# Re-partitioning the input-projection pool's large buffers, with a streamed preparation path for the later token blocks and a new interleave of projection and gating steps

A Trainium2 kernel in Tile, reviewed for correctness before it was run.

## The reference

~~~python
import jax, jax.numpy as jnp
from jax import lax
import numpy as np
D_MODEL = 1024
BATCH = 1
SEQ = 2048
DEPTH = 1
MIX_WIDTH = D_MODEL
HEAD_DIM = 64
ATTN_WIDTH = MIX_WIDTH // 2
ATTN_HEADS = ATTN_WIDTH // HEAD_DIM
SGU_WIDTH = MIX_WIDTH - ATTN_WIDTH
SGU_GROUP_DIM = 64
SGU_GROUPS = SGU_WIDTH // SGU_GROUP_DIM
SGU_CHUNK = 128
DILATED_PATTERNS = ((128, 1), (512, 4), (2048, 16))
BLOCK_Q = 128
ROPE_THETA = 500000.0
ROT_DIM = HEAD_DIM // 4
ROT_HALF = ROT_DIM // 2
D_FF = ((8 * D_MODEL // 3 + 255) // 256) * 256
IN_PROJ_WIDTH = 3 * ATTN_WIDTH + 2 * SGU_WIDTH
RMS_EPS = 1e-6
LN_EPS = 1e-5
kernel_name = "hymba_dilated_attn_gmlp_sandwich_block"
def rms_norm(x, gain):
    xf = x.astype(jnp.float32)
    y = xf * lax.rsqrt(jnp.mean(xf * xf, axis=-1, keepdims=True) + RMS_EPS)
    return (y * gain.astype(jnp.float32)).astype(x.dtype)
def layer_norm(x, gain, bias):
    xf = x.astype(jnp.float32)
    mu = jnp.mean(xf, axis=-1, keepdims=True)
    xc = xf - mu
    y = xc * lax.rsqrt(jnp.mean(xc * xc, axis=-1, keepdims=True) + LN_EPS)
    return (y * gain.astype(jnp.float32) + bias.astype(jnp.float32)).astype(x.dtype)
def partial_rotary(x, positions):
    inv_freq = ROPE_THETA ** (-jnp.arange(0, ROT_DIM, 2, dtype=jnp.float32) / ROT_DIM)
    ang = positions.astype(jnp.float32)[:, :, None, None] * inv_freq
    cos, sin = jnp.cos(ang), jnp.sin(ang)
    xf = x.astype(jnp.float32)
    x1 = xf[..., :ROT_HALF]
    x2 = xf[..., ROT_HALF:ROT_DIM]
    out = jnp.concatenate([x1 * cos - x2 * sin, x2 * cos + x1 * sin, xf[..., ROT_DIM:]], axis=-1)
    return out.astype(x.dtype)
def dilated_window_attention(q, k, v, window, dilation):
    B, H, S, Dh = q.shape
    L = S // dilation
    W = window // dilation
    nblk = -(-L // BLOCK_Q)
    Lp = nblk * BLOCK_Q
    def strided(t):
        return t.reshape(B, H, L, dilation, Dh).transpose(0, 1, 3, 2, 4)
    qs, ks, vs = strided(q), strided(k), strided(v)
    qs = jnp.pad(qs, ((0, 0), (0, 0), (0, 0), (0, Lp - L), (0, 0)))
    kv_pad = ((0, 0), (0, 0), (0, 0), (W, Lp - L), (0, 0))
    kp = jnp.pad(ks, kv_pad)
    vp = jnp.pad(vs, kv_pad)
    blk = jnp.arange(nblk)[:, None]
    col = jnp.arange(BLOCK_Q + W)[None, :]
    idx = blk * BLOCK_Q + col
    kb = kp[:, :, :, idx]
    vb = vp[:, :, :, idx]
    qb = qs.reshape(B, H, dilation, nblk, BLOCK_Q, Dh)
    scale = 1.0 / np.sqrt(HEAD_DIM)
    s = jnp.einsum('bhrnqd,bhrnkd->bhrnqk', qb, kb,
                   preferred_element_type=jnp.float32) * scale
    row = jnp.arange(BLOCK_Q)[:, None]
    dist = row + W - jnp.arange(BLOCK_Q + W)[None, :]
    key_pos = jnp.arange(nblk)[:, None, None] * BLOCK_Q + jnp.arange(BLOCK_Q + W)[None, None, :] - W
    mask = (dist >= 0)[None] & (dist <= W)[None] & (key_pos >= 0)
    s = jnp.where(mask, s, jnp.finfo(jnp.float32).min)
    m = jnp.max(s, axis=-1, keepdims=True)
    p = jnp.exp(s - m)
    denom = jnp.sum(p, axis=-1, keepdims=True)
    o = jnp.einsum('bhrnqk,bhrnkd->bhrnqd', p, vb.astype(jnp.float32)) / denom
    lse = (m + jnp.log(denom))[..., 0]
    o = o.reshape(B, H, dilation, Lp, Dh)[:, :, :, :L]
    lse = lse.reshape(B, H, dilation, Lp)[:, :, :, :L]
    o = o.transpose(0, 1, 3, 2, 4).reshape(B, H, S, Dh)
    lse = lse.transpose(0, 1, 3, 2).reshape(B, H, S)
    return o, lse
def dilated_mixture_attention(q, k, v):
    outs, lses = [], []
    for window, dilation in DILATED_PATTERNS:
        o, lse = dilated_window_attention(q, k, v, window, dilation)
        outs.append(o)
        lses.append(lse)
    wts = jax.nn.softmax(jnp.stack(lses, axis=0), axis=0)
    o = jnp.sum(wts[..., None] * jnp.stack(outs, axis=0), axis=0)
    return o.astype(q.dtype)
def spatial_gating(u, v, ln_gain, ln_bias, w_spatial, b_spatial):
    B, S, _ = u.shape
    u = jax.nn.gelu(u, approximate=False)
    v = layer_norm(jax.nn.gelu(v, approximate=False), ln_gain, ln_bias)
    vc = v.reshape(B, S // SGU_CHUNK, SGU_CHUNK, SGU_GROUPS, SGU_GROUP_DIM)
    causal = jnp.tril(jnp.ones((SGU_CHUNK, SGU_CHUNK), dtype=bool))
    w = jnp.where(causal[None], w_spatial, 0.0).astype(v.dtype)
    mixed = jnp.einsum('gij,bnjgc->bnigc', w, vc) + b_spatial.T[:, :, None].astype(v.dtype)
    return u * mixed.reshape(B, S, SGU_WIDTH)
def setup_inputs(seed: int = 0) -> dict:
    key = jax.random.key(seed)
    ks = jax.random.split(key, 20)
    f32 = jnp.float32
    def nrm(k, shape, scale):
        return jax.random.normal(k, shape, f32) * scale
    def gain(k, width):
        return 1.0 + 0.05 * jax.random.normal(k, (DEPTH, width), f32)
    x = jax.random.normal(ks[0], (BATCH, SEQ, D_MODEL), f32)
    offsets = jax.random.randint(ks[1], (BATCH, 1), 0, 4096, dtype=jnp.int32)
    positions = (jnp.arange(SEQ, dtype=jnp.int32)[None, :] + offsets).astype(jnp.int32)
    return {
        "x": x,
        "positions": positions,
        "pre_mix_norm": gain(ks[2], D_MODEL),
        "w_in": nrm(ks[3], (DEPTH, D_MODEL, IN_PROJ_WIDTH), D_MODEL ** -0.5),
        "sgu_ln_gain": gain(ks[4], SGU_WIDTH),
        "sgu_ln_bias": nrm(ks[5], (DEPTH, SGU_WIDTH), 0.02),
        "sgu_w_spatial": nrm(ks[6], (DEPTH, SGU_GROUPS, SGU_CHUNK, SGU_CHUNK), 0.5 * SGU_CHUNK ** -0.5),
        "sgu_b_spatial": 1.0 + nrm(ks[7], (DEPTH, SGU_GROUPS, SGU_CHUNK), 0.1),
        "attn_out_norm": gain(ks[8], ATTN_WIDTH),
        "sgu_out_norm": gain(ks[9], SGU_WIDTH),
        "w_out": nrm(ks[10], (DEPTH, MIX_WIDTH, D_MODEL), MIX_WIDTH ** -0.5),
        "post_mix_norm": gain(ks[11], D_MODEL),
        "pre_ffn_norm": gain(ks[12], D_MODEL),
        "w_gate": nrm(ks[13], (DEPTH, D_MODEL, D_FF), D_MODEL ** -0.5),
        "w_up": nrm(ks[14], (DEPTH, D_MODEL, D_FF), D_MODEL ** -0.5),
        "w_down": nrm(ks[15], (DEPTH, D_FF, D_MODEL), D_FF ** -0.5),
        "post_ffn_norm": gain(ks[16], D_MODEL),
    }
def reference(x, positions, pre_mix_norm, w_in, sgu_ln_gain, sgu_ln_bias, sgu_w_spatial,
              sgu_b_spatial, attn_out_norm, sgu_out_norm, w_out, post_mix_norm,
              pre_ffn_norm, w_gate, w_up, w_down, post_ffn_norm):
    B, S, _ = x.shape
    for l in range(DEPTH):
        h = rms_norm(x, pre_mix_norm[l])
        proj = h @ w_in[l]
        q, k, v_a, u, v_s = jnp.split(
            proj, [ATTN_WIDTH, 2 * ATTN_WIDTH, 3 * ATTN_WIDTH, 3 * ATTN_WIDTH + SGU_WIDTH], axis=-1)
        q = partial_rotary(q.reshape(B, S, ATTN_HEADS, HEAD_DIM), positions).transpose(0, 2, 1, 3)
        k = partial_rotary(k.reshape(B, S, ATTN_HEADS, HEAD_DIM), positions).transpose(0, 2, 1, 3)
        v_a = v_a.reshape(B, S, ATTN_HEADS, HEAD_DIM).transpose(0, 2, 1, 3)
        attn = dilated_mixture_attention(q, k, v_a)
        attn = attn.transpose(0, 2, 1, 3).reshape(B, S, ATTN_WIDTH)
        sgu = spatial_gating(u, v_s, sgu_ln_gain[l], sgu_ln_bias[l],
                             sgu_w_spatial[l], sgu_b_spatial[l])
        mixed = jnp.concatenate([rms_norm(attn, attn_out_norm[l]),
                                 rms_norm(sgu, sgu_out_norm[l])], axis=-1)
        y = mixed @ w_out[l]
        x = x + rms_norm(y, post_mix_norm[l])
        h = rms_norm(x, pre_ffn_norm[l])
        f = (jax.nn.silu(h @ w_gate[l]) * (h @ w_up[l])) @ w_down[l]
        x = x + rms_norm(f, post_ffn_norm[l])
    return x
_drawn_inputs = setup_inputs
def setup_inputs(seed=0):
    import zlib
    import numpy as np
    out = dict(_drawn_inputs(seed))
    spreads = {}
    factors = {'sgu_ln_gain': 6.077, 'sgu_ln_bias': 32.533}
    for name, (base, spread) in spreads.items():
        noise = np.random.default_rng([zlib.crc32(name.encode()), seed]).standard_normal(out[name].shape)
        drawn = base * np.exp(spread * noise) if base else spread * noise
        out[name] = __import__('jax').numpy.asarray(drawn.astype(out[name].dtype))
    for name, factor in factors.items():
        out[name] = (out[name] * factor).astype(out[name].dtype)
    return out
~~~

## The kernel before

This version passed the check below.

Parts that the change does not touch are left out, as marked.

~~~python
from contextlib import ExitStack
from itertools import islice
import numpy as np
import concourse.bass as bass
import concourse.tile as tile
from concourse import mybir
from concourse.masks import make_identity
F32 = mybir.dt.float32
F32R = mybir.dt.float32r
I32 = mybir.dt.int32
AF = mybir.ActivationFunctionType
ALU = mybir.AluOpType
PSUM = bass.MemoryType.PSUM
DRAM = bass.MemoryType.DRAM
P = 128
SEQ = 2048
DM = 1024
NM = 4
TB = 512
NH = 8
HD = 64
DFF = 2816
NFF = DFF // P
NG = NFF // 2
PROD = (1, 2, 5, 6, 3, 7, 4)
KT = DM // P
NEG = -1.0e30
RMS_EPS = 1e-6
LN_EPS = 1e-5
PI = float(np.float32(3.1415925))
# ... lines 31 to 57 left out
W_RAW = 3
HP_W = 1000
HP_E = 1000
HP_Q = 200
HP_O = 100
HP_P = -20
WARM = 24
W_KEPT = 10
SU_AT = 1
T_BUF = 5
HEAD_AT = 8
PV_LAG = 1
GATE_LAG = 1
PV_BUF = 3
R1 = 1.2
R2 = 1.1
W_SPL = 4
ST_AT = 10
F_RAW = 4
F_SUM = 6
F_OUT = 8
F_CMB = 4
# ... lines 80 to 82 left out
C_TRIL = 1152
C_FREQ = 1280
C_W = 1281
class Body:
    def __init__(self, tc, ctx, t):
        self.tc, self.nc, self.ctx, self.t = tc, tc.nc, ctx, t
        self.const = ctx.enter_context(tc.tile_pool(name="const", bufs=1))
        self.dram = ctx.enter_context(tc.tile_pool(name="scr", bufs=1, space=DRAM))
        self.early = ExitStack()
        self.psd = self.early.enter_context(tc.tile_pool(name="psd", bufs=4, space=PSUM, side="right"))
        self.psq = self.early.enter_context(tc.tile_pool(name="psq", bufs=2, space=PSUM))
        self.psv = self.early.enter_context(tc.tile_pool(name="psv", bufs=2, space=PSUM))
        self.tiny = ctx.enter_context(tc.tile_pool(name="tiny", bufs=1))
        self.wp = ctx.enter_context(tc.tile_pool(name="wp", bufs=1))
        self.wr = self.early.enter_context(tc.tile_pool(name="wr", bufs=1))
        d = self.dram
        self.kT = [[d.tile([512, TB], F32, name=f"kT{m}_{s}") for s in range(2)] for m in range(NM)]
        self.qT = [[d.tile([512, TB], F32, name=f"qT{m}_{s}") for s in range(2)] for m in range(NM)]
        self.vD = [d.tile([NH, TB, P], F32, name=f"vD{m}") for m in range(NM)]
        self.wc = [[d.tile([P, 512], F32, name=f"wc{c}_{k}") for k in range(KT)] for c in range(5)]
# ... lines 103 to 107 left out
        self.fD = [d.tile([NFF, P, TB], F32, name=f"fD{m}") for m in range(2)]
        self.fS = [[d.tile([P, TB], F32, name=f"fS{i}_{g}") for g in range(NG)] for i in range(8)]
        self.tS = [[d.tile([P, TB], F32, name=f"tS{i}_{g}") for g in range(NG)] for i in range(8)]
        self.rR = [d.tile([TB], F32, name=f"rR{m}") for m in range(NM)]
        self.aT = [d.tile([4, P, TB], F32, name=f"aT{m}") for m in range(NM)]
        self.sT = [d.tile([4, P, TB], F32, name=f"sT{m}") for m in range(NM)]
        self.x1 = [d.tile([TB, DM], F32, name=f"x1_{m}") for m in range(NM)]
        self.hD = d.tile([KT, 2, P, TB], F32, name="hD")
        self.rA = [d.tile([2 * TB], F32, name=f"rA{x}") for x in range(2)]
    def dma(self, out, in_):
# ... lines 118 to 121 left out
        self.nc.sync.dma_start(out, in_)
    def put(self, out, in_):
        if out.dtype == F32R:
            out = out.bitcast(F32)
# ... lines 126 to 128 left out
    def rstd(self, ss, n, inv_n, eps, name, parts=P):
        v = self.nc.vector
        a = self.tiny.tile([parts, n], F32, name=name + "_a", tag="rs_a", bufs=2, padded_shape=[P, 32])
        y = self.tiny.tile([parts, n], F32, name=name + "_y", tag="rs_y", bufs=5, padded_shape=[P, 32])
        w = self.tiny.tile([parts, n], F32, name=name + "_w", tag="rs_w", bufs=2, padded_shape=[P, 32])
# ... lines 134 to 141 left out
    def wtile(self, src, perm=False, shape=None, save=None, pool=None, bufs=None):
        nc = self.nc
        pool, bufs = (pool, bufs) if pool else (self.wp, W_SPL)
        raw = self.wr.tile([P, 512], F32, name="w_raw", tag="w_raw", bufs=W_RAW)
        hi = pool.tile([P, 512], F32R, name="w_hi", tag="w_hi", bufs=bufs)
        lo = pool.tile([P, 512], F32R, name="w_lo", tag="w_lo", bufs=bufs)
# ... lines 148 to 161 left out
    def wcached(self, src, saved, perm):
        raw = self.wr.tile([P, 512], F32, name="w_raw", tag="w_raw", bufs=W_RAW)
        hi = self.wp.tile([P, 512], F32R, name="w_hi", tag="w_hi", bufs=W_SPL)
        lo = self.wp.tile([P, 512], F32R, name="w_lo", tag="w_lo", bufs=W_SPL)
# ... lines 166 to 174 left out
    def group(self, nk, load, mms, evac, tail=2):
        nc = self.nc
        banks = [self.psd.tile([P, 512], F32, name="d", tag="d") for _ in range(4)]
# ... lines 178 to 194 left out
    def setup(self, pool):
        nc = self.nc
        c = self.const
        self.ident = c.tile([P, P], F32, name="ident")
        make_identity(nc, self.ident)
        self.su_pool = pool
    def setup_gains(self):
        nc, t, c, pool = self.nc, self.t, self.const, self.su_pool
        self.gT = c.tile([P, 40], F32, name="gT")
        gl = pool.tile([40, P], F32, name="gl")
# ... lines 205 to 208 left out
        ps = self.psq.tile([P, 512], F32, name="qk", tag="qk")
        nc.tensor.transpose(ps[:, 0:32], gl[0:32], self.ident[0:32, 0:32])
        nc.scalar.copy(self.gT[:, 0:32], ps[:, 0:32])
    def consts(self, pool):
        self.cs0 = pool.tile([P, C_W - C_TRIL], F32, name="cs0")
        self.dma(self.cs0, self.t["consts"][:, C_TRIL:C_W])
    def trig(self, pool):
        nc, t, v = self.nc, self.t, self.nc.vector
        pi = pool.tile([P, P], I32, name="pos_i")
        for i in range(8):
            self.dma(pi[16 * i:16 * i + 16], t["positions"].rearrange("o (g t) -> (o g) t", t=P))
        a = pool.tile([P, P], F32, name="ang")
        k = pool.tile([P, P], F32, name="ang_k")
# ... lines 222 to 232 left out
        s = pool.tile([P, P], F32, name="sin_t")
        c = pool.tile([P, P], F32, name="cos_t")
        nc.scalar.activation(s, a, AF.Sin)
        nc.scalar.activation(c, k, AF.Sin)
        self.cosD = self.dram.tile([8, SEQ], F32, name="cosD")
        self.sinD = self.dram.tile([8, SEQ], F32, name="sinD")
        for src, dst in ((s, self.sinD), (c, self.cosD)):
            self.dma(dst.rearrange("i (g t) -> (i g) t", t=P), src)
    def spatial(self, pool):
        nc = self.nc
        w = pool.tile([P, 8, P], F32, name="wsp")
        self.dma(w, self.t["sgu_w_spatial"][0].rearrange("g i j -> i g j"))
        tril = self.cs0[:, 0:P]
        nc.vector.tensor_tensor(w, w, tril.unsqueeze(1).broadcast_to([P, 8, P]), ALU.mult)
        wsh = pool.tile([P, 8, P], F32R, name="wsh")
        wsl = pool.tile([P, 8, P], F32R, name="wsl")
        for half in range(2):
            ps = self.psq.tile([P, 512], F32, name="qk", tag="qk")
            for g in range(4):
                nc.tensor.transpose(ps[:, g * P:(g + 1) * P], w[:, 4 * half + g, :], self.ident)
            h = wsh[:, 4 * half:4 * half + 4, :].rearrange("p g i -> p (g i)")
            lo = wsl[:, 4 * half:4 * half + 4, :].rearrange("p g i -> p (g i)")
            nc.scalar.copy(h, ps)
            nc.vector.tensor_tensor(lo, ps, h.bitcast(F32), ALU.subtract)
        self.wsD = self.dram.tile([P, 2, 8, P], F32, name="wsD")
        self.dma(self.wsD[:, 0], wsh)
        self.dma(self.wsD[:, 1], wsl)
    def prep(self, src, pool, tag, gcol, hi, lo, r=None, first=False):
        nc = self.nc
        def load(n):
            xs[n] = pool.tile([P, 4, 512], F32, name="xs", tag=tag[0], bufs=tag[1])
            for j in range(4):
                self.dma(xs[n][:, j, :], src[j * P:(j + 1) * P, 512 * n:512 * n + 512])
                yield
        xs = [None, None]
        if r is None:
            ss = self.tiny.tile([P, 2, 4], F32, name="ss", tag="ss", bufs=4)
            if first:
                drain(load(0), load(1))
                self.setup_gains()
            for n in range(2):
                if not first:
                    yield from load(n)
                for j in range(4):
                    nc.scalar.activation(self.junk, xs[n][:, j, :], AF.Square, accum_out=ss[:, n, j:j + 1])
            if first:
                ps = self.psq.tile([P, 512], F32, name="qk", tag="qk")
                for i in range(WARM):
                    nc.tensor.transpose(ps[:, (i % 4) * P:(i % 4 + 1) * P], xs[1][:, i % 4, 0:P], self.ident)
            nc.vector.tensor_tensor(ss[:, 0, :], ss[:, 0, :], ss[:, 1, :], ALU.add)
            r = self.rstd(ss[:, 0, :], 4, 1.0 / DM, RMS_EPS, "nr")
        for n in range(2):
            if xs[n] is None:
                yield from load(n)
            for j in range(4):
                nc.scalar.activation(xs[n][:, j, :], xs[n][:, j, :], AF.Copy, scale=r[:, j:j + 1])
            for kt in range(4 * n, 4 * n + 4):
                ps = self.psq.tile([P, 512], F32, name="qk", tag="qk")
                c = (kt % 4) * P
                for j in range(4):
                    nc.tensor.transpose(ps[:, j * P:(j + 1) * P], xs[n][:, j, c:c + P], self.ident)
                g = self.gT[:, gcol + kt:gcol + kt + 1]
                nc.scalar.activation(hi[kt], ps, AF.Copy, scale=g)
                nc.vector.scalar_tensor_tensor(lo[kt], ps, g, hi[kt].bitcast(F32), ALU.mult, ALU.subtract)
                yield
    def stats(self, m, pool):
        nc = self.nc
        ss = self.tiny.tile([P, 2, 4], F32, name="ss", tag="ss", bufs=4)
        for n in range(2):
            for j in range(4):
                xr = pool.tile([P, 512], F32, name="xst", tag="xst", bufs=2)
                self.dma(xr, self.t["x"][0, m * TB + j * P:m * TB + (j + 1) * P, 512 * n:512 * n + 512])
                nc.scalar.activation(self.junk, xr, AF.Square, accum_out=ss[:, n, j:j + 1])
                yield
        nc.vector.tensor_tensor(ss[:, 0, :], ss[:, 0, :], ss[:, 1, :], ALU.add)
        r = self.rstd(ss[:, 0, :], 4, 1.0 / DM, RMS_EPS, "nr")
        self.r0[m] = self.tiny.tile([P, 4], F32, name="r0", tag="r0", bufs=2)
        nc.vector.tensor_copy(self.r0[m], r)
    def ip_load(self, c):
        first, self.seen[c] = not self.seen[c], True
        w_in = self.t["w_in"][0].rearrange("(k p) c -> k p c", p=P)
        if not first:
            return lambda k: self.wcached(w_in[k, :, c * 512:(c + 1) * 512], self.wc[c][k], c < 2)
        return lambda k: self.wtile(w_in[k, :, c * 512:(c + 1) * 512], save=self.wc[c][k])
    def ip_load2(self, c, pool):
        self.seen[c] = True
        w_in = self.t["w_in"][0].rearrange("(k p) c -> k p c", p=P)
        kept = {}
        def load(k):
            kept[k] = self.wtile(w_in[k, :, c * 512:(c + 1) * 512], perm=c < 2, pool=pool, bufs=W_KEPT)
            return kept[k]
        def again(k):
            self.dma(self.wc[c][k], kept[k][1])
            return kept.pop(k)
        return load, again
    def ip_tiles(self, m, pool):
        self.h[m] = [[pool.tile([P, TB], F32R, name=n, tag=n, bufs=KT) for _ in range(KT)] for n in ("hh", "hl")]
        return self.h[m]
    def ip_start(self, m, pool, first=False):
        hh, hl = self.ip_tiles(m, pool)
        yield from self.prep(self.t["x"][0, m * TB:(m + 1) * TB], self.ip, ("big", 4), 0, hh, hl, self.r0[m], first)
    def ip_keep(self, m):
        for k in range(KT):
            for i in range(2):
                self.dma(self.hD[k, i], self.h[m][i][k])
                yield
    def ip_again(self, m):
        h = self.ip_tiles(m, self.ip)
        for k in range(KT):
            for i in range(2):
                self.put(h[i][k], self.hD[k, i])
            yield
    def tok(self, m):
        hh, hl = self.h[m]
        def mms(k, w, b):
            s = slice(b * P, (b + 1) * P)
            return ((hh[k][:, s], w[0]), (hh[k][:, s], w[1]), (hl[k][:, s], w[0]))
        return mms
    def feat(self, m):
        hh, hl = self.h[m]
        def mms(k, w, b):
            s = slice(b * P, (b + 1) * P)
            return ((w[0][:, s], hh[k]), (w[0][:, s], hl[k]), (w[1][:, s], hh[k]))
        return mms
    def rotary(self, m, pool, tabs, n=1):
        rows = slice(m * TB, (m + 1) * TB)
        cs = pool.tile([P, TB], F32, name="cs", tag="cs", bufs=n)
        sn = pool.tile([P, TB], F32, name="sn", tag="sn", bufs=n)
# ... lines 361 to 364 left out
    def ip_kq(self, m, sec, load, tabs):
        nc, pool, v = self.nc, self.ip, self.nc.vector
        scr = (self.qT, self.kT)[sec][m]
        def evac(b, ps):
            cs, sn = tabs[m]
            oh = pool.tile([P, TB], F32R, name="io", tag="io", bufs=4)
            ol = pool.tile([P, TB], F32R, name="io", tag="io", bufs=4)
            ohv, olv, src = self.s4(oh), self.s4(ol), self.i4(ps)
            if b == 0:
                u = pool.tile([P, TB], F32, name="rot", tag="io", bufs=4)
                w = pool.tile([P, TB], F32, name="rot", tag="io", bufs=4)
# ... lines 376 to 385 left out
    def ip_v(self, m, load):
        nc, pool, v = self.nc, self.ip, self.nc.vector
        def evac(b, ps):
            pv = ps.rearrange("p (h e d) -> p h e d", h=4, e=2)
            for e in range(2):
                vo = pool.tile([P, 4, 2, HD], F32R, name="io", tag="io", bufs=4)
                nc.scalar.copy(vo[:, :, e, :], pv[:, :, e, :])
                v.tensor_tensor(vo[:, :, 1 - e, :], pv[:, :, e, :], vo[:, :, e, :].bitcast(F32), ALU.subtract)
                self.dma(self.vD[m][e::2, b * P:(b + 1) * P, :].rearrange("h p d -> p h d"),
                         vo.rearrange("p h s d -> p h (s d)"))
        yield from self.group(KT, load, self.tok(m), evac)
    def ip_qkv(self, m):
        tabs = {}
        self.rotary(m, self.ip, tabs)
        yield from self.ip_kq(m, 1, self.ip_load(1), tabs)
        yield from self.ip_kq(m, 0, self.ip_load(0), tabs)
        yield from self.ip_v(m, self.ip_load(2))
    def ip_su(self, m):
        nc, pool, v = self.nc, self.ip, self.nc.vector
        lng = pool.tile([P, 512], F32, name="lng", tag="cs", bufs=1)
        lnb = pool.tile([P, 512], F32, name="lnb", tag="sn", bufs=1)
        self.dma(lng, self.t["sgu_ln_gain"][0].partition_broadcast(P))
        self.dma(lnb, self.t["sgu_ln_bias"][0].partition_broadcast(P))
        part = self.su[m] = {}
        vs = [None] * 4
        st = self.tiny.tile([P, 4, 3], F32, name="st", tag="st", bufs=2)
        def evac_s(b, ps):
            vs[b] = pool.tile([P, 512], F32, name="vs", tag="io", bufs=4)
            nc.scalar.activation(vs[b], ps, AF.Gelu, accum_out=st[:, b, 0:1])
            v.tensor_scalar(st[:, b, 1:2], st[:, b, 0:1], -1.0 / 512, None, ALU.mult)
            nc.scalar.activation(self.junk, vs[b], AF.Square, bias=st[:, b, 1:2], accum_out=st[:, b, 2:3])
            if b < 3:
                return
            r = self.rstd(st[:, :, 2], 4, 1.0 / 512, LN_EPS, "ln")
            vh, vl = (pool.tile([P, 4, 512], F32R, name=n, tag="big", bufs=4) for n in ("vh", "vl"))
            part["vh"], part["vl"] = vh, vl
            for j in range(4):
                v.scalar_tensor_tensor(vs[j], vs[j], st[:, j, 1:2], lng, ALU.add, ALU.mult)
                v.scalar_tensor_tensor(vs[j], vs[j], r[:, j:j + 1], lnb, ALU.mult, ALU.add)
                nc.scalar.copy(vh[:, j, :], vs[j])
                v.tensor_tensor(vl[:, j, :], vs[j], vh[:, j, :].bitcast(F32), ALU.subtract)
        yield from self.group(KT, self.ip_load(4), self.tok(m), evac_s)
        def evac_u(b, ps):
            if b == 0:
                part["ug"] = pool.tile([P, 4, 512], F32, name="ug", tag="big", bufs=4)
            nc.scalar.activation(part["ug"][:, b, :], ps, AF.Gelu)
        yield from self.group(KT, self.ip_load(3), self.tok(m), evac_u)
    def ip_gate(self, m):
        nc, pool, v = self.nc, self.ip, self.nc.vector
        part = self.su.pop(m)
        vh, vl, ug = part["vh"], part["vl"], part["ug"]
        ws = pool.tile([P, 2, 8, P], F32R, name="ws", tag="big", bufs=4)
        self.dma(ws, self.wsD)
        for _ in range(GATE_LAG):
            yield
        for g2 in range(4):
            ps = self.psq.tile([P, 512], F32, name="qk", tag="qk")
            for gg in range(2):
                g = 2 * g2 + gg
                o = ps[:, gg * 256:(gg + 1) * 256]
                c = slice(g * 64, (g + 1) * 64)
                nc.tensor.matmul(o, ws[:, 0, g, :], vh[:, :, c], start=True, stop=False)
                nc.tensor.matmul(o, ws[:, 0, g, :], vl[:, :, c], start=False, stop=False)
                nc.tensor.matmul(o, ws[:, 1, g, :], vh[:, :, c], start=False, stop=True)
            for gg in range(2):
                g = 2 * g2 + gg
                uv = ug[:, :, g * 64:(g + 1) * 64]
                v.scalar_tensor_tensor(uv, ps[:, gg * 256:(gg + 1) * 256].rearrange("p (n c) -> p n c", n=4),
                                       self.gT[:, 24 + g:25 + g], uv, ALU.add, ALU.mult)
            yield
        ss = self.tiny.tile([P, 4], F32, name="ssg", tag="ssg", bufs=2)
        for j in range(4):
            nc.scalar.activation(self.junk, ug[:, j, :], AF.Square, accum_out=ss[:, j:j + 1])
        r = self.rstd(ss, 4, 1.0 / 512, RMS_EPS, "sg")
        for j in range(4):
            nc.scalar.activation(ug[:, j, :], ug[:, j, :], AF.Copy, scale=r[:, j:j + 1])
        for _ in range(GATE_LAG):
            yield
        for ft in range(4):
            ps = self.psq.tile([P, 512], F32, name="qk", tag="qk")
            for j in range(4):
                nc.tensor.transpose(ps[:, j * P:(j + 1) * P], ug[:, j, ft * P:(ft + 1) * P], self.ident)
            o = pool.tile([P, TB], F32, name="io", tag="io", bufs=4)
            nc.scalar.activation(o, ps, AF.Copy, scale=self.gT[:, 12 + ft:13 + ft])
            self.dma(self.sT[m][ft], o)
            yield
# ... lines 472 to 477 left out
    def attn_pools(self, pool):
        self.ap = pool
        self.cst = pool.tile([P, C_TRIL], F32, name="cst")
        self.dma(self.cst, self.t["consts"][:, 0:C_TRIL])
    def stacks(self, x, h):
# ... lines 483 to 486 left out
        qs = pool.tile([P, 4, 2, P], F32R, name="qs", tag="qs", bufs=1)
        ql = pool.tile([P, 4, 2, P], F32R, name="ql", tag="ql", bufs=1)
        ks = [pool.tile([P, TB], F32R, name="ks", tag="ks", bufs=4) for _ in range(nkm)]
# ... lines 490 to 497 left out
        k1 = pool.tile([P, 8 + x, P], F32R, name="k1", tag="k1", bufs=1, padded_shape=[P, 9, P])
# ... lines 499 to 504 left out
    def values(self, x, h):
        pool = self.ap
        nkm = 2 * (x + 1)
        v4 = [pool.tile([P, 4, P], F32R, name="v4", tag="v4", bufs=4) for _ in range(nkm)]
        n0 = 0 if x == 0 else 7
        v1t = pool.tile([P, 8 * (x + 1) - n0, P], F32R, name="v1", tag="v1", bufs=1, padded_shape=[P, 9, P])
# ... lines 511 to 520 left out
    def lanes(self, acc, op, name):
        nc, v = self.nc, self.nc.vector
        red = self.tiny.tile([P, 32], F32, name=name + "_r", tag="ln_r", bufs=2)
        oth = self.tiny.tile([P, 32], F32, name=name + "_o", tag="ln_o", bufs=2)
        tr = self.ap.tile([P, 1024], F32, name=name + "_t", tag="mt", bufs=1)
# ... lines 526 to 531 left out
    def to_row(self, src, dst, name):
        t = self.tiny.tile([32, 32], F32, name=name + "_w", tag="ln_w", bufs=2)
# ... lines 534 to 562 left out
    def scores(self, x, h, st):
# ... lines 564 to 598 left out
        macc = pool.tile([P, 1024], F32, name="macc", tag="acc", bufs=2)
        S = []
        seen = set()
        for us, cm in tiles:
            ps = self.psq.tile([P, 512], F32, name="qk", tag="qk")
# ... lines 604 to 621 left out
            s = pool.tile([P, 512], F32, name="S", tag="S", bufs=self.sbufs)
# ... lines 623 to 642 left out
    def mix(self, x, h, st, pair):
# ... lines 644 to 646 left out
        mb = pool.tile([P, 1024], F32, name="mb", tag="mt", bufs=1)
# ... lines 648 to 651 left out
        dacc = pool.tile([P, 1024], F32, name="dacc", tag="acc", bufs=2)
        yield
        A, B = (slice(0, 64), slice(64, 128)) if h % 2 == 0 else (slice(64, 128), slice(0, 64))
        a1 = pool.tile([P, 1024], F32, name="a1", tag="a1", bufs=1)
        if h % 2 == 0:
            pair["at"] = pool.tile([P, 1024], F32, name="at", tag="at", bufs=1)
            pair["un"] = pool.tile([P, 1024], F32, name="un2", tag="un2", bufs=1)
            pair["rb"] = pool.tile([P, 1024], F32, name="rb", tag="rb", bufs=1)
# ... lines 660 to 662 left out
        for phase in range(2):
            sel = [(us, s) for (us, cm), s in zip(tiles, S) if (cm is None) == (phase == 1)]
            banks = [self.psv.tile([P, 512], F32, name="pv", tag="pv") for _ in range(2)]
# ... lines 666 to 675 left out
            todo = []
            def pv(us, ph, pl, phase=phase, banks=banks, first=first, last=last):
                nonlocal cnt
                off = 0
# ... lines 680 to 702 left out
            for us, s in sel:
# ... lines 704 to 712 left out
                ph = pool.tile([P, 512], F32R, name="ph", tag="ph", bufs=PV_BUF)
                pl = pool.tile([P, 512], F32R, name="pl", tag="pl", bufs=PV_BUF)
# ... lines 715 to 743 left out
        dd = self.dram.tile([1024], F32, name=f"dd{x}_{h}")
# ... lines 745 to 766 left out
    def out_rows(self, m, n_k, load, ops, res, gain, dst, keep):
        nc, v, pool = self.nc, self.nc.vector, self.fp
        y = [self.yp.tile([P, 4, 512], F32, name="y", tag="y", bufs=2) for _ in range(2)]
        ss = self.tiny.tile([P, 2, 4], F32, name="ssy", tag="ssy", bufs=3)
        grow = []
        for n in range(2):
            g = pool.tile([P, 512], F32, name="grow", tag="grow", bufs=1)
            self.dma(g, self.t[gain][0, 512 * n:512 * n + 512].partition_broadcast(P))
            grow.append(g)
        if keep:
            sk = self.tiny.tile([P, 2, 4], F32, name="ssk", tag="ssk", bufs=3)
# ... lines 778 to 780 left out
        def fetch(i):
            if i < 8:
                n, j = todo[i]
                xs[i] = self.xr[0].tile([P, 512], F32, name="xr", tag=self.xr[1], bufs=self.xr[2])
# ... lines 785 to 804 left out
        if keep:
            v.tensor_tensor(sk[:, 0, :], sk[:, 0, :], sk[:, 1, :], ALU.add)
            r1 = self.rstd(sk[:, 0, :], 4, 1.0 / DM, RMS_EPS, "pk")
            if m >= 2:
                w = self.xr[0].tile([P, 32], F32, name="pkw", tag="pkw", bufs=1)
                x = self.xr[0].tile([P, 32], F32, name="pkx", tag="pkx", bufs=1)
# ... lines 811 to 815 left out
            else:
                self.r1[m] = self.tiny.tile([P, 4], F32, name="r1", tag="r1", bufs=2)
                v.tensor_copy(self.r1[m], r1)
        yield
    def out_proj(self, m):
        nc, t, v, pool = self.nc, self.t, self.nc.vector, self.fp
        ah = [self.fa.tile([P, TB], F32R, name="ah", tag="ah", bufs=KT) for _ in range(KT)]
        al = [self.fa.tile([P, TB], F32R, name="al", tag="al", bufs=KT) for _ in range(KT)]
        rb = pool.tile([P, TB], F32, name="rbw", tag="tmp", bufs=T_BUF)
        order = [4, 5, 6, 7, 0, 1, 2, 3]
        with self.tc.high_priority(HP_O):
            for kt in order:
                raw = pool.tile([P, TB], F32, name="araw", tag="tmp", bufs=T_BUF)
                if kt < 4:
                    if kt == 0:
                        self.dma(rb, self.rA[m // 2][(m % 2) * TB:(m % 2 + 1) * TB].partition_broadcast(P))
                    self.dma(raw, self.aT[m][kt])
                    v.tensor_tensor(raw, raw, rb, ALU.mult)
                    g = self.gT[:, 8 + kt:9 + kt]
                    nc.scalar.activation(ah[kt], raw, AF.Copy, scale=g)
                    v.scalar_tensor_tensor(al[kt], raw, g, ah[kt].bitcast(F32), ALU.mult, ALU.subtract)
                else:
                    self.dma(raw, self.sT[m][kt - 4])
                    nc.scalar.copy(ah[kt], raw)
                    v.tensor_tensor(al[kt], raw, ah[kt].bitcast(F32), ALU.subtract)
        w_out = t["w_out"][0].rearrange("(k p) c -> k p c", p=P)
        def ops(k, w, b):
            s = slice(b * P, (b + 1) * P)
            k = order[k]
            return ((ah[k][:, s], w[0]), (ah[k][:, s], w[1]), (al[k][:, s], w[0]))
        rows = slice(m * TB, (m + 1) * TB)
        yield from self.out_rows(m, KT, lambda k, n: self.wtile(w_out[order[k], :, 512 * n:512 * n + 512]), ops,
                                 t["x"][0, rows], "post_mix_norm", self.x1[m], True)
    def ffn_prep(self, m):
        pool = self.fp
        ah = [self.fa.tile([P, TB], F32R, name="ah", tag="ah", bufs=KT) for _ in range(KT)]
        al = [self.fa.tile([P, TB], F32R, name="al", tag="al", bufs=KT) for _ in range(KT)]
        self.act = ah, al
        yield from self.prep(self.x1[m], self.fa, ("xs", 1), 16, ah, al, self.r1[m])
    def ffn_up(self, m):
        nc, t, v, pool = self.nc, self.t, self.nc.vector, self.fp
        ah, al = self.act
        wg = t["w_gate"][0].rearrange("(k p) c -> p k c", p=P)
        wu = t["w_up"][0].rearrange("(k p) c -> p k c", p=P)
        self.f = [None] * NFF, [None] * NFF
        for g in range(NFF // 2):
            cols = slice(256 * g, 256 * g + 256)
            def load(k):
                ks = slice(2 * k, 2 * k + 2)
                return (self.wtile(wg[:, ks, cols], shape=2), self.wtile(wu[:, ks, cols], shape=2))
            def feat(k, w, b):
                wh, wl = w[b // 2]
                out = []
                for kk in range(2):
                    s = slice(256 * kk + 128 * (b % 2), 256 * kk + 128 * (b % 2) + 128)
                    kt = 2 * k + kk
                    out += [(wh[:, s], ah[kt]), (wh[:, s], al[kt]), (wl[:, s], ah[kt])]
                return out
            hold = {}
            def evac(b, ps, g=g, hold=hold):
                if b < 2:
                    s = pool.tile([P, TB], F32, name="sil", tag="tmp", bufs=T_BUF)
# ... lines 878 to 885 left out
    def fsplit(self, ff, s, pool, nb):
        fh, fl = self.f
        fh[ff] = pool.tile([P, TB], F32R, name="fh", tag="fh", bufs=nb)
        fl[ff] = pool.tile([P, TB], F32R, name="fl", tag="fl", bufs=nb)
# ... lines 890 to 892 left out
    def ffn_down(self, m):
# ... lines 894 to 896 left out
        def load_d(k, n):
            s = pool.tile([P, TB], F32, name="araw", tag="tmp", bufs=T_BUF)
# ... lines 899 to 906 left out
    def split(self, src, pool=None, bufs=W_SPL):
        nc, pool = self.nc, pool or self.wp
        hi = pool.tile([P, 512], F32R, name="w_hi", tag="w_hi", bufs=bufs)
        lo = pool.tile([P, 512], F32R, name="w_lo", tag="w_lo", bufs=bufs)
# ... lines 911 to 917 left out
    def gain_b(self, i, ps, slot, b=None):
        nc, v, q = self.nc, self.nc.vector, self.nc.gpsimd
        A, B, D, E = (slot(n) for n in range(4))
# ... lines 921 to 935 left out
    def st_raw(self, g, n, pool):
        w = self.t[("w_gate", "w_up")[n]][0].rearrange("(k p) c -> p k c", p=P)
        r = []
        for j in range(2):
            r.append((pool.tile([P, 1024], F32, name="raw", tag="raw", bufs=F_RAW) if n == 0 else
                      pool.tile([P, 1024], F32, name="rau", tag="rau", bufs=2)).rearrange("p (k c) -> p k c", k=4))
# ... lines 942 to 945 left out
    def st_prep(self, pool):
# ... lines 947 to 950 left out
        def keep(i, kt, src):
            hi = self.hp.tile([P, TB], F32R, name="th", tag="th", bufs=28)
            lo = self.hp.tile([P, TB], F32R, name="tl", tag="tl", bufs=28)
# ... lines 954 to 956 left out
        rr = [pool.tile([P, TB], F32, name="rr", tag="rr", bufs=2) for _ in range(2)]
        for blk in range(2):
            self.dma(rr[blk], self.rR[2 + blk].partition_broadcast(P))
        for kt in range(4):
            qd = pool.tile([P, 4, TB], F32, name="qd", tag="qd", bufs=1)
            for blk in range(2):
                for half in range(2):
                    xs = pool.tile([P, 4, P], F32, name="xs", tag="xs", bufs=2)
                    c = (4 * half + kt) * P
                    self.dma(xs, self.x1[2 + blk].rearrange("(j p) c -> p j c", p=P)[:, :, c:c + P])
                    ps = self.psq.tile([P, 512], F32, name="qk", tag="qk")
# ... lines 968 to 988 left out
    def st_up(self, pool, spool):
        nc, t, v, q = self.nc, self.t, self.nc.vector, self.nc.gpsimd
        used = 0
        for g in range(NG):
            both = []
            wr = pool.tile([P, 2, 1024], F32, name="wd", tag="wd", bufs=1)
            for k in range(2):
                self.dma(wr[:, k], t["w_down"][0, 256 * g + P * k:256 * g + P * k + P])
            for n in range(2):
                r = self.raw0 if g == 0 and n == 0 else self.st_raw(g, n, self.rw if n == 0 else pool)
                a11, a12, a21, a22 = (r[j][:, :, P * i:P * i + P] for i in range(2) for j in range(2))
                s1, s2, s3, s4 = (spool.tile([P, 4, P], F32, name="ss", tag="ss", bufs=F_SUM) for _ in range(4))
# ... lines 1001 to 1006 left out
                slots = [spool.tile([P, TB], F32, name="fe", tag="fe", bufs=2) if n == 0 and j in (0, 3) else
                         pool.tile([P, TB], F32, name="fs", tag="fs", bufs=F_OUT) for j in range(4)]
                for i in PROD:
                    hi, lo = self.split(left[i])
                    ps = self.psf[used >= 4 and used % 2].tile([P, 512], F32, name="d", tag="d")
# ... lines 1012 to 1032 left out
            s1, s2, s4 = (pool.tile([P, TB], F32, name="fc", tag="fc", bufs=F_CMB) for _ in range(3))
# ... lines 1034 to 1040 left out
    def st_down(self, pool, deep):
        nc, t, v, q = self.nc, self.t, self.nc.vector, self.nc.gpsimd
        wd = t["w_down"][0].rearrange("(k p) c -> k p c", p=P)
        slots = [pool.tile([P, 4, 512], F32, name="sl", tag="sl", bufs=4) for _ in range(4)]
        grow = pool.tile([P, 2, 512], F32, name="gr", tag="gr", bufs=1)
        self.dma(grow.rearrange("p n c -> p (n c)"), t["post_ffn_norm"][0].partition_broadcast(P))
        ss = self.tiny.tile([P, 2, 2, 4], F32, name="ssf", tag="ssf", bufs=2)
        right = {1: lambda k: wd[2 * k, :, 0:512], 2: lambda k: wd[2 * k + 1, :, 0:512],
                 3: lambda k: wd[2 * k + 1, :, 512:1024]}
        def load(i, k):
            early = i == PROD[0]
            r = (self.rw if early else deep).tile([P, 2, 512], F32, name="raw", tag="raw", bufs=F_RAW if early else 6)
# ... lines 1053 to 1058 left out
        def rows(blk, js, r):
            dst = t["out"][0, (2 + blk) * TB:(3 + blk) * TB]
            for j in js:
                for n in range(2):
                    xr = pool.tile([P, 512], F32, name="xr", tag="xr", bufs=4)
# ... lines 1064 to 1086 left out
        for i in PROD:
            banks = [self.psf[PROD.index(i) % 2].tile([P, 512], F32, name="d", tag="d") for _ in range(4)]
# ... lines 1089 to 1107 left out
        yield
def _merge(a, na, b, nb):
    ia = ib = 0
    live = {0: a, 1: b}
    while live:
        if 1 not in live or (0 in live and ia * nb <= ib * na):
            w = 0
        else:
            w = 1
        try:
            next(live[w])
        except StopIteration:
            del live[w]
# ... lines 1121 to 1124 left out
        yield
def drain(*gens):
    for g in gens:
        for _ in g:
            pass
def chain(*gens):
    for g in gens:
        yield from g
def call(f, *a):
    f(*a)
    yield
def merge(a, na, b, nb):
    drain(_merge(a, na, b, nb))
def build(tc, t):
    with ExitStack() as ctx:
        b = Body(tc, ctx, t)
        b.junk = b.const.tile([P, 512], mybir.dt.bfloat16, name="junk")
        ipx = ExitStack()
        ip = ipx.enter_context(tc.tile_pool(name="ip", bufs=1, side="left"))
        b.ip = ip
        with tc.tile_pool(name="sp", bufs=1, side="right") as sp:
            with tc.tile_pool(name="su", bufs=1) as su:
                b.setup(su)
                drain(b.ip_start(0, sp, True))
                b.consts(sp)
                b.trig(su)
                w = [b.ip_load2(c, sp) for c in range(3)]
                tabs = {}
                g = b.ip_kq(0, 1, w[1][0], tabs)
                for _ in range(SU_AT):
                    next(g)
                p = b.ip_start(1, ip)
                drain(_merge(g, 10 - SU_AT, chain(islice(p, 8), call(b.rotary, 0, sp, tabs, 2), p), 17))
            with tc.tile_pool(name="su2", bufs=1) as su:
                b.spatial(su)
            b.rotary(1, sp, tabs, 2)
            drain(_merge(chain(b.ip_kq(1, 1, w[1][1], tabs), *(b.ip_kq(m, 0, w[0][m], tabs) for m in range(2)),
                               *(b.ip_v(m, w[2][m]) for m in range(2))), 50, chain(b.ip_keep(0), b.stats(2, sp), b.stats(3, sp)),
                         36))
        atx = ExitStack()
        at = atx.enter_context(tc.tile_pool(name="at", bufs=1, side="right"))
        b.attn_pools(at)
        b.sbufs = 12
        ssq = at.tile([P, 1024], F32, name="ssq")
        b.ssq = [ssq, ssq]
        def heads(x):
            st, pair = {}, {}
            yield from b.scores(x, 0, st)
            for h in range(NH):
                ahead = b.scores(x, h + 1, st) if h + 1 < NH else iter(())
                for step in b.mix(x, h, st, pair):
                    yield
                    if step:
                        next(ahead, None)
                        yield
                for _ in ahead:
                    yield
            yield from b.attn_norm(x)
        G = 8 + 2 * GATE_LAG
        g0 = b.ip_gate(0)
        w1 = chain(b.ip_su(1), b.ip_again(0), _merge(b.ip_su(0), 10, b.ip_gate(1), G), islice(g0, GATE_LAG + 4),
                   _merge(b.ip_start(2, ip), 16, g0, GATE_LAG + 4), b.ip_su(2),
                   _merge(b.ip_qkv(2), 30, b.ip_gate(2), 2 * G), b.ip_start(3, ip), b.ip_su(3),
                   _merge(b.ip_qkv(3), 30, b.ip_gate(3), 2 * G))
        first = heads(0)
        next(first)
        drain(islice(w1, HEAD_AT))
        merge(w1, 4 * 50 + 24 + 4 * G - HEAD_AT, first, 175 * R1)
        ipx.close()
        ffx, fax = ExitStack(), ExitStack()
        ff = ffx.enter_context(tc.tile_pool(name="ff", bufs=1, side="left"))
        fa = fax.enter_context(tc.tile_pool(name="fa", bufs=1, side="left"))
        b.ff_pools(ff, fa, ff, (ff, "tmp", T_BUF, 3))
        merge(chain(b.out_proj(0), b.out_proj(1), b.ffn_prep(0), b.ffn_up(0),
                    _merge(b.ffn_down(0), 49, b.ffn_prep(1), 12), b.ffn_up(1)), 269, heads(1), (8 * 29 + 1) * R2)
        atx.close()
        with tc.tile_pool(name="ob", bufs=1, side="right") as ob:
            b.ff_pools(ff, fa, ff, (ob, "xr", 8, 8))
            drain(b.out_proj(2))
            b.ff_pools(ff, ob, ob, (ob, "xr", 8, 8))
            drain(b.out_proj(3))
        fax.close()
        b.rw = ctx.enter_context(tc.tile_pool(name="rw", bufs=1, side="right"))
        hpx = ExitStack()
        b.hp = hpx.enter_context(tc.tile_pool(name="hp", bufs=1, side="right"))
        b.ff_pools(ff, None, ff, (ff, "tmp", T_BUF, T_BUF - 1))
        with tc.tile_pool(name="pp", bufs=1, side="right") as pp:
            d1 = b.ffn_down(1)
            drain(islice(d1, ST_AT))
            sp = b.st_prep(pp)
            merge(d1, 49 - ST_AT, chain(islice(sp, 20), call(b.st_first), sp), 29)
        ffx.close()
        b.early.close()
        b.psf = [ctx.enter_context(tc.tile_pool(name=f"psf{i}", bufs=4, space=PSUM, side=side))
                 for i, side in enumerate(("left", "right"))]
        with tc.tile_pool(name="us", bufs=1, side="right") as us:
            with tc.tile_pool(name="up", bufs=1, side="left") as up:
                drain(b.st_up(up, us))
        with tc.tile_pool(name="dn", bufs=1, side="left") as dn:
            hpx.close()
            with tc.tile_pool(name="dw", bufs=1, side="right") as dw:
                drain(b.st_down(dn, dw))
_INS = ["x", "positions", "pre_mix_norm", "w_in", "sgu_ln_gain", "sgu_ln_bias", "sgu_w_spatial", "sgu_b_spatial",
        "attn_out_norm", "sgu_out_norm", "w_out", "post_mix_norm", "pre_ffn_norm", "w_gate", "w_up", "w_down",
        "post_ffn_norm"]
def kernel(**inputs):
# ... lines 1231 to 1234 left out
    for name in _INS:
        a = np.ascontiguousarray(inputs[name])
        arrays[f"in_{name}"] = a
        args[name] = nc.dram_tensor(f"in_{name}", a.shape, mybir.dt.from_np(a.dtype), kind="ExternalInput").ap()
    c = shape_constants()
    arrays["consts"] = c
    args["consts"] = nc.dram_tensor("consts", c.shape, F32, kind="ExternalInput").ap()
    args["out"] = nc.dram_tensor("out", (1, SEQ, DM), F32, kind="ExternalOutput").ap()
# ... lines 1243 to 1247 left out
~~~

## The change

The four 8 KiB slots shared under tag "big" are split by role: two for `vh`/`vl`, one "ug" slot, and two 4 KiB "sm" slots for the halved gating weights and for streamed input. Blocks 2 and 3 already have their RMS factor from `stats`, so `prep_known` streams x in 256-column pieces and normalises and transposes each piece as it arrives. `trail` runs that preparation a step behind the last matmul group that reads the previous block's `hh`/`hl`, so the tensor engine does not wait at block boundaries. The pool should keep its total size, and the arithmetic should not change.

~~~diff
--- before.py
+++ after.py
@@ -256,12 +256,13 @@
             nc.vector.tensor_tensor(lo, ps, h.bitcast(F32), ALU.subtract)
         self.wsD = self.dram.tile([P, 2, 8, P], F32, name="wsD")
         self.dma(self.wsD[:, 0], wsh)
         self.dma(self.wsD[:, 1], wsl)
-    def prep(self, src, pool, tag, gcol, hi, lo, r=None, first=False):
+    def prep(self, src, at, gcol, hi, lo, r=None, first=False):
         nc = self.nc
         def load(n):
-            xs[n] = pool.tile([P, 4, 512], F32, name="xs", tag=tag[0], bufs=tag[1])
+            pool, tag, bufs = at[n]
+            xs[n] = pool.tile([P, 4, 512], F32, name="xs", tag=tag, bufs=bufs)
             for j in range(4):
                 self.dma(xs[n][:, j, :], src[j * P:(j + 1) * P, 512 * n:512 * n + 512])
                 yield
         xs = [None, None]
@@ -294,8 +295,31 @@
                 g = self.gT[:, gcol + kt:gcol + kt + 1]
                 nc.scalar.activation(hi[kt], ps, AF.Copy, scale=g)
                 nc.vector.scalar_tensor_tensor(lo[kt], ps, g, hi[kt].bitcast(F32), ALU.mult, ALU.subtract)
                 yield
+    def prep_known(self, src, pool, tag, gcol, hi, lo, r):
+        nc = self.nc
+        xs = [None] * 4
+        def load(i):
+            xs[i] = pool.tile([P, 4, 256], F32, name="xk", tag=tag, bufs=2)
+            self.put(xs[i], src.rearrange("(j p) c -> p j c", p=P)[:, :, 256 * i:256 * i + 256])
+        load(0)
+        load(1)
+        yield
+        for kt in range(KT):
+            i, c = kt // 2, kt % 2 * P
+            if c == 0:
+                for j in range(4):
+                    nc.scalar.activation(xs[i][:, j, :], xs[i][:, j, :], AF.Copy, scale=r[:, j:j + 1])
+            ps = self.psq.tile([P, 512], F32, name="qk", tag="qk")
+            for j in range(4):
+                nc.tensor.transpose(ps[:, j * P:(j + 1) * P], xs[i][:, j, c:c + P], self.ident)
+            g = self.gT[:, gcol + kt:gcol + kt + 1]
+            nc.scalar.activation(hi[kt], ps, AF.Copy, scale=g)
+            nc.vector.scalar_tensor_tensor(lo[kt], ps, g, hi[kt].bitcast(F32), ALU.mult, ALU.subtract)
+            if c and i < 2:
+                load(i + 2)
+            yield
     def stats(self, m, pool):
         nc = self.nc
         ss = self.tiny.tile([P, 2, 4], F32, name="ss", tag="ss", bufs=4)
         for n in range(2):
@@ -327,11 +351,14 @@
         return load, again
     def ip_tiles(self, m, pool):
         self.h[m] = [[pool.tile([P, TB], F32R, name=n, tag=n, bufs=KT) for _ in range(KT)] for n in ("hh", "hl")]
         return self.h[m]
-    def ip_start(self, m, pool, first=False):
+    def ip_start(self, m, pool, xs, first=False):
         hh, hl = self.ip_tiles(m, pool)
-        yield from self.prep(self.t["x"][0, m * TB:(m + 1) * TB], self.ip, ("big", 4), 0, hh, hl, self.r0[m], first)
+        yield from self.prep(self.t["x"][0, m * TB:(m + 1) * TB], xs, 0, hh, hl, first=first)
+    def ip_next(self, m):
+        hh, hl = self.ip_tiles(m, self.ip)
+        yield from self.prep_known(self.t["x"][0, m * TB:(m + 1) * TB], self.ip, "sm", 0, hh, hl, self.r0[m])
     def ip_keep(self, m):
         for k in range(KT):
             for i in range(2):
                 self.dma(self.hD[k, i], self.h[m][i][k])
@@ -416,9 +443,9 @@
             nc.scalar.activation(self.junk, vs[b], AF.Square, bias=st[:, b, 1:2], accum_out=st[:, b, 2:3])
             if b < 3:
                 return
             r = self.rstd(st[:, :, 2], 4, 1.0 / 512, LN_EPS, "ln")
-            vh, vl = (pool.tile([P, 4, 512], F32R, name=n, tag="big", bufs=4) for n in ("vh", "vl"))
+            vh, vl = (pool.tile([P, 4, 512], F32R, name=n, tag="big", bufs=2) for n in ("vh", "vl"))
             part["vh"], part["vl"] = vh, vl
             for j in range(4):
                 v.scalar_tensor_tensor(vs[j], vs[j], st[:, j, 1:2], lng, ALU.add, ALU.mult)
                 v.scalar_tensor_tensor(vs[j], vs[j], r[:, j:j + 1], lnb, ALU.mult, ALU.add)
@@ -426,28 +453,30 @@
                 v.tensor_tensor(vl[:, j, :], vs[j], vh[:, j, :].bitcast(F32), ALU.subtract)
         yield from self.group(KT, self.ip_load(4), self.tok(m), evac_s)
         def evac_u(b, ps):
             if b == 0:
-                part["ug"] = pool.tile([P, 4, 512], F32, name="ug", tag="big", bufs=4)
+                part["ug"] = pool.tile([P, 4, 512], F32, name="ug", tag="ug", bufs=1)
             nc.scalar.activation(part["ug"][:, b, :], ps, AF.Gelu)
         yield from self.group(KT, self.ip_load(3), self.tok(m), evac_u)
     def ip_gate(self, m):
         nc, pool, v = self.nc, self.ip, self.nc.vector
         part = self.su.pop(m)
         vh, vl, ug = part["vh"], part["vl"], part["ug"]
-        ws = pool.tile([P, 2, 8, P], F32R, name="ws", tag="big", bufs=4)
-        self.dma(ws, self.wsD)
+        ws = [pool.tile([P, 2, 4, P], F32R, name="ws", tag="sm", bufs=2) for _ in range(2)]
+        for i in range(2):
+            self.dma(ws[i], self.wsD[:, :, 4 * i:4 * i + 4])
         for _ in range(GATE_LAG):
             yield
         for g2 in range(4):
             ps = self.psq.tile([P, 512], F32, name="qk", tag="qk")
             for gg in range(2):
                 g = 2 * g2 + gg
+                w = ws[g // 4]
                 o = ps[:, gg * 256:(gg + 1) * 256]
                 c = slice(g * 64, (g + 1) * 64)
-                nc.tensor.matmul(o, ws[:, 0, g, :], vh[:, :, c], start=True, stop=False)
-                nc.tensor.matmul(o, ws[:, 0, g, :], vl[:, :, c], start=False, stop=False)
-                nc.tensor.matmul(o, ws[:, 1, g, :], vh[:, :, c], start=False, stop=True)
+                nc.tensor.matmul(o, w[:, 0, g % 4, :], vh[:, :, c], start=True, stop=False)
+                nc.tensor.matmul(o, w[:, 0, g % 4, :], vl[:, :, c], start=False, stop=False)
+                nc.tensor.matmul(o, w[:, 1, g % 4, :], vh[:, :, c], start=False, stop=True)
             for gg in range(2):
                 g = 2 * g2 + gg
                 uv = ug[:, :, g * 64:(g + 1) * 64]
                 v.scalar_tensor_tensor(uv, ps[:, gg * 256:(gg + 1) * 256].rearrange("p (n c) -> p n c", n=4),
@@ -850,9 +879,9 @@
         pool = self.fp
         ah = [self.fa.tile([P, TB], F32R, name="ah", tag="ah", bufs=KT) for _ in range(KT)]
         al = [self.fa.tile([P, TB], F32R, name="al", tag="al", bufs=KT) for _ in range(KT)]
         self.act = ah, al
-        yield from self.prep(self.x1[m], self.fa, ("xs", 1), 16, ah, al, self.r1[m])
+        yield from self.prep(self.x1[m], [(self.fa, "xs", 1)] * 2, 16, ah, al, self.r1[m])
     def ffn_up(self, m):
         nc, t, v, pool = self.nc, self.t, self.nc.vector, self.fp
         ah, al = self.act
         wg = t["w_gate"][0].rearrange("(k p) c -> p k c", p=P)
@@ -1129,8 +1158,17 @@
             pass
 def chain(*gens):
     for g in gens:
         yield from g
+def trail(a, b):
+    next(b)
+    yield from islice(a, 2)
+    for _ in range(6):
+        next(b)
+        yield
+        yield from islice(a, 1)
+    yield from a
+    yield from b
 def call(f, *a):
     f(*a)
     yield
 def merge(a, na, b, nb):
@@ -1144,17 +1182,17 @@
         b.ip = ip
         with tc.tile_pool(name="sp", bufs=1, side="right") as sp:
             with tc.tile_pool(name="su", bufs=1) as su:
                 b.setup(su)
-                drain(b.ip_start(0, sp, True))
+                drain(b.ip_start(0, sp, [(ip, "big", 2)] * 2, True))
                 b.consts(sp)
                 b.trig(su)
                 w = [b.ip_load2(c, sp) for c in range(3)]
                 tabs = {}
                 g = b.ip_kq(0, 1, w[1][0], tabs)
                 for _ in range(SU_AT):
                     next(g)
-                p = b.ip_start(1, ip)
+                p = b.ip_start(1, ip, [(ip, "ug", 1), (sp, "xs", 1)])
                 drain(_merge(g, 10 - SU_AT, chain(islice(p, 8), call(b.rotary, 0, sp, tabs, 2), p), 17))
             with tc.tile_pool(name="su2", bufs=1) as su:
                 b.spatial(su)
             b.rotary(1, sp, tabs, 2)
@@ -1180,17 +1218,17 @@
                 for _ in ahead:
                     yield
             yield from b.attn_norm(x)
         G = 8 + 2 * GATE_LAG
-        g0 = b.ip_gate(0)
-        w1 = chain(b.ip_su(1), b.ip_again(0), _merge(b.ip_su(0), 10, b.ip_gate(1), G), islice(g0, GATE_LAG + 4),
-                   _merge(b.ip_start(2, ip), 16, g0, GATE_LAG + 4), b.ip_su(2),
-                   _merge(b.ip_qkv(2), 30, b.ip_gate(2), 2 * G), b.ip_start(3, ip), b.ip_su(3),
+        su0, su2, qkv2 = b.ip_su(0), b.ip_su(2), b.ip_qkv(2)
+        w1 = chain(b.ip_su(1), b.ip_again(0), _merge(islice(su0, 10), 10, b.ip_gate(1), G), trail(su0, b.ip_next(2)),
+                   _merge(islice(su2, 10), 10, b.ip_gate(0), G), su2,
+                   _merge(islice(qkv2, 20), 20, b.ip_gate(2), 4 * G // 3), trail(qkv2, b.ip_next(3)), b.ip_su(3),
                    _merge(b.ip_qkv(3), 30, b.ip_gate(3), 2 * G))
         first = heads(0)
         next(first)
         drain(islice(w1, HEAD_AT))
-        merge(w1, 4 * 50 + 24 + 4 * G - HEAD_AT, first, 175 * R1)
+        merge(w1, 4 * 50 + 4 * G - HEAD_AT, first, 175 * R1)
         ipx.close()
         ffx, fax = ExitStack(), ExitStack()
         ff = ffx.enter_context(tc.tile_pool(name="ff", bufs=1, side="left"))
         fa = fax.enter_context(tc.tile_pool(name="fa", bufs=1, side="left"))
~~~

## The check

The check is the build for the chip, then a run in the instruction-level simulator with its race detector on. The run must end, and the outputs must be finite and agree with the reference within bounds. The ways it can end:

A. it passes
B. a data race: two accesses to the same memory (SBUF, PSUM or DRAM) that nothing orders, a PSUM bank conflict among them
C. a semaphore race: a wait that different increments can meet, or an increment or clear that is not ordered with a wait and can change what the wait sees
D. deadlock or hang: instructions wait on each other for ever, whether the build finds the cycle, the simulator stops, or the run times out
E. NaN or inf turns up in an output or on the way
F. wrong values: finite, but they differ from the reference by more than the check allows
G. a read of memory that was never written or still holds another tile's data, or an access out of bounds
H. the build refuses the kernel: no space, an operand or instruction that the hardware rules do not allow, or a check of the builder such as low-precision accumulation
I. the chip stops the program with an error

## The review, before the run

The main risks are slot deadlock and SBUF space, followed by indexing and generator mechanics. Tile generates the semaphores. What is checked below is that each tile's first write needs only slots whose last readers are emitted earlier.

**Tag "sm" (2 slots).**
- `ip_gate(1)` takes both slots for `ws`. Its last matmul is at gate step 5, and the `_merge` drains it before `trail(su0, b.ip_next(2))` issues `load(0)` and `load(1)`.
- `load(2)` is emitted after kt=1 and `load(3)` after kt=3 (`if c and i < 2`). By then both transposes of the piece being replaced are out.
- `ip_gate(0)` follows a finished `trail`. `ip_next(3)` follows a drained `ip_gate(2)`, and `ip_gate(3)` comes later still.

**Tag "big" (2 slots).**
- Block 0's preparation uses both slots and finishes.
- `vh`/`vl` of su0 are first written near su0 step 10. With G = 10 the merge alternates, so gate(1) has then emitted 9 steps, and its reads of the old `vh`/`vl` ended at step 5.
- su2 against gate(0) has the same pattern. su3 starts after gate(2) is drained.

**Tag "ug" (1 slot).** It holds block 1's `xs[0]`, then ug of 1, 0, 2 and 3 in turn. Each `evac_u` comes after the previous gate has been drained by its `_merge`.

**Tags "hh"/"hl" (8 slots each).** This place deserves the least trust.
- `trail` consumes two steps of the last reader, then alternates. Piece kt is therefore written after steps 0..kt+1, while it needs only h[kt] of the old block released.
- kt = 6 and 7 wait for `yield from a`. That also covers a group that finishes its last two k bank by bank.
- The last readers are right: su0's section-3 group for block 0, and the `ip_v` group for block 2.
- If the hidden `group` lagged further, `hi[kt]` would only wait. The matmuls it waits for use "d" banks and weight slots, not "qk".

**Tags "io", "cs", "sn".** su2 with gate(0) repeats the su0/gate(1) pattern. For qkv2 with gate(2), the ratio 20 : 13 gives the same order as 30 : 20 over the gate's ten steps. lng/lnb and rotary tables do not overlap in program order.

**Space.**
- `ip` goes from 4×8 KiB to 2×8 + 8 + 2×4 KiB, which is unchanged.
- `sp` gains 8 KiB: hh/hl 32768, weights 40960, cs/sn 8192, xst 4096, xs 8192 and cs0 about 544, giving 94752 B. With su2 at 12288 B the sum is 107040 B.
- The `at` pool later occupies the same budget beside the same `ip`, `wp`, `wr`, `tiny` and `const`. Its visible tiles sum to 108032 B, and that phase already built. The new peak is about 1 KB below it.

**Generators.**
- `islice(su0, 10)` and `islice(qkv2, 20)` consume exactly that many steps.
- `ip_next` yields 9 times and `trail` calls `next` 7 times, so no StopIteration escapes.
- The generators are lazy, so `self.h[0]` is read after `ip_again(0)` and `self.h[2]` after `ip_next(2)`. `su.pop(0)` runs after su0 is complete.

**Indexing.** `256 * i + c` equals 128·kt. The "(j p) c -> p j c" layout matches the transpose destinations `j * P`. Scaling runs once per piece, when c == 0. `ws[g // 4]` with `g % 4` matches `wsD[:, :, 4 * i:4 * i + 4]`.

**Initialisation and DRAM.** `r0[2]` and `r0[3]` are written by `stats` and fit in two buffers. Blocks 0 and 1 still compute their own factor, since `r` defaults to None. `wsD` is written in full before it is read in halves, and Tile tracks the overlap. `x` is a read-only input.

**PSUM.** Each "qk" tile is still filled, in the columns that are read, before it is read. Accumulation flags and group order in the gate are unchanged, and `prep_known` only transposes.

**Numerics.** The products and splits are the same as before, only loaded in narrower pieces.

Chances: A 0.88, B 0.01, C 0.01, D 0.04, E 0.01, F 0.01, G 0.01, H 0.03, I 0.00.

Forecast: A

## The result

The version passed the check. It also gave the right result on a Trainium2 chip.

## Which parts matter

Each of these was run through the same check:

- the change without its part at lines 430 to 438 (from `part["ug"] = pool.tile([P, 4, 512], F32, name="ug", tag="big", bufs=4)`) of the kernel before: was refused by the build ("AssertionError: In a pool, same tags must have the same bufs, align_bytes and offset, but bufs 4 != 2 or align_bytes 32 != 32 or offset None != None for big /   line 1160, in chain: yield from g /   line 459, in ip_su: yield from self.group(KT, self.ip_load(3), self.tok(m), evac_u)")

## Why

The version passed, so the question is what closes each risky place. One part was taken out and run; the other counts below are read from the code.

**One slot count per tag.** In pool `ip`, "big" is now requested with 2 by `[(ip, "big", 2)] * 2` and by `vh`/`vl`. "ug" is requested with 1 by `ip_start(1, ...)` and `evac_u`, and "sm" with 2 by `ws` and `prep_known`. Leaving out the part with `ug` and the allocation and load of `ws` put `bufs=4` back beside 2. The build refused it: "In a pool, same tags must have the same bufs, align_bytes and offset, but bufs 4 != 2". Those sites must therefore move together.

**`xs` of block 1.** `prep` has no `r` there. Both halves are loaded and squared before `rstd`, and both are transposed after it, so they must be live together. `[(ip, "ug", 1), (sp, "xs", 1)]` gives each its own slot.

With one slot for both, the first write of `xs[1]` would come earlier in code and wait for `xs[0]`. The later transposes of `xs[0]` would wait, through `r`, for the squares of `xs[1]`, which is a cycle (not run). `ffn_prep` may use one slot because it passes `self.r1[m]`: its second load comes after the transposes of `xs[0]`.

**"sm" with two slots.** `prep_known` takes both slots, then `if c and i < 2: load(i + 2)` issues `load(2)` after kt=1 and `load(3)` after kt=3. Each follows the last transposes of the piece it replaces. The gate before has been drained by its `_merge`. Issuing a third load at the start would wait on transposes later in code (not run).

**"hh"/"hl".** `trail` takes two steps of the last reading group, then alternates six times, so piece kt is written after kt+2 group steps. Pieces 6 and 7 come after `yield from a`. Ten steps per group and `tail=2` fit six k steps plus four bank steps, but the body of `group` is left out. The readers chosen are the last ones: the section-3 group of `su0` and `ip_v` of block 2.

**"big" and "ug".** With G = 10, `_merge(islice(su0, 10), 10, b.ip_gate(1), G)` alternates exactly as the first ten steps did before the change. The gate's matmuls end at its step 5, before the new `vh` near `su0` step 10. `ug` is first written in the second group, after the gate has been drained. The ratio 20 : 13 places the ten steps of `ip_gate(2)` where 30 : 20 did.

**Values.** `256 * i + c` equals 128·kt, and scaling runs once per piece under `if c == 0`. `ws[g // 4]` with `g % 4` matches `wsD[:, :, 4 * i:4 * i + 4]`; a plain `g` would run past the four entries (not run).

In the gate's bank, group gg=0 ends before gg=1 starts. The Trainium skill's PSUM page says a starting matmul clears the written-bits of the whole bank, on the quadrants it writes, but not the data, so the finished sums remain.

**Not settled.** No run removed `trail`, `prep_known` or the second `xs` slot alone. Whether a wrong `trail` count would deadlock or only stall is not shown. No timing is shown either.

## On a chip

The result reports the right output on a Trainium2 chip as well, so correctness there rests on that run and not on the simulator alone. Whether the new interleave keeps the tensor engine busier at block boundaries is shown by nothing here.

## The review in hindsight

The forecast was right. The step that covered the place the review trusted least was the count for "hh"/"hl", "Piece kt is therefore written after steps 0..kt+1", together with naming the true last reader of each block. The counts for the other tags covered the remaining slot questions. No run isolates any of these steps.

There are two gaps. The review checked lifetimes per tag but never that every site of a tag asks for the same `bufs`. The only run with a part left out shows the build enforces this, and the printed lines for "big", "ug" and "sm" let it be checked at every printed site.

On block 1's `xs` it said that "ug" holds `xs[0]` and counted 8192 B of `xs` in `sp`. It did not say why `xs[1]` needs a different slot, or why `ffn_prep` may still use a single one.

The remark that a lagging group "would only wait" is firmer than the printed code allows, though the forecast did not need it.

## What to carry to other kernels

When a shared tag is split by role, list every site of each tag in that pool and compare the `bufs` values first, because the build refuses a mismatch within a pool. Then, for each slot, find the last reader of the old tile in code order and check that it stands before the first write of the new one, or, if it comes later, that it does not wait, directly or through other work, for that write. A helper that takes its slots as an argument needs this check for each caller.
